# A change to a kernel

A Trainium2 kernel in raw Bass. Each change is traced through the code before it is run; then its result is given, and at the end why.

## The inputs

From the reference program:

~~~python
D_MODEL = 1024
BATCH = 1
SEQ = 512
DEPTH = 1
CHUNK = 64
ATT_HEADS = 8
ATT_KV_HEADS = 2
HEAD_DIM = 64
WINDOW = 128
WIN_CHUNKS = WINDOW // CHUNK
ATT_WIDTH = ATT_HEADS * HEAD_DIM
KV_WIDTH = ATT_KV_HEADS * HEAD_DIM
SSD_INNER = D_MODEL
SSD_HEAD_DIM = 64
SSD_HEADS = SSD_INNER // SSD_HEAD_DIM
SSD_GROUPS = 2
SSD_STATE = 64
CONV_WIDTH = 4
SSD_CONV_DIM = SSD_INNER + 2 * SSD_GROUPS * SSD_STATE
DT_MIN = 0.001
DT_MAX = 0.1
N_EXPERT_GROUPS = 4
EXPERTS_PER_GROUP = 8
N_EXPERTS = N_EXPERT_GROUPS * EXPERTS_PER_GROUP
TOP_K_INNER = 2
D_FF_EXPERT = 256
PLE_DIM = 256
LN_EPS = 1e-5
RMS_EPS = 1e-5
DN_ALPHA = (2 * DEPTH) ** 0.25
DN_BETA = (8 * DEPTH) ** -0.25
NEG_INF = -1e30
IN_PROJ_DIM = ATT_WIDTH + 2 * KV_WIDTH + SSD_INNER + SSD_CONV_DIM + SSD_HEADS + 2 * D_MODEL
kernel_name = 'hybrid_swa_ssd_hmoe_deepnorm'
~~~

The reference program's inputs, by name, type and shape:

~~~text
x: float32 [1, 512, 1024]
p: float32 [1, 1, 512, 256]
ln0_w: float32 [1024]
ln0_b: float32 [1024]
w_in: float32 [1, 1024, 5136]
b_gate: float32 [1, 2, 1024]
conv_w: float32 [1, 4, 1280]
conv_b: float32 [1, 1280]
dt_bias: float32 [1, 16]
a_log: float32 [1, 16]
d_skip: float32 [1, 16]
ssd_norm_w: float32 [1, 1024]
sinks: float32 [1, 8]
w_out_attn: float32 [1, 512, 1024]
w_out_ssd: float32 [1, 1024, 1024]
w_out: float32 [1, 1024, 1024]
ln1_w: float32 [1, 1024]
ln1_b: float32 [1, 1024]
w_router_group: float32 [1, 1024, 4]
b_router_group: float32 [1, 4]
w_router_expert: float32 [1, 1024, 32]
b_router_expert: float32 [1, 32]
w_exp_gate: float32 [1, 4, 8, 1024, 256]
w_exp_up: float32 [1, 4, 8, 1024, 256]
w_exp_down: float32 [1, 4, 8, 256, 1024]
w_ple: float32 [1, 256, 1024]
w_ple_gate: float32 [1, 1024, 1024]
b_ple_gate: float32 [1, 1024]
ln2_w: float32 [1, 1024]
ln2_b: float32 [1, 1024]
~~~

## The kernel

This version passes the check below. Parts that the changes do not touch are left out, as marked.

~~~python
from contextlib import ExitStack
import concourse.bass as bass
from concourse import mybir
ALU = mybir.AluOpType
ACT = mybir.ActivationFunctionType
F32 = mybir.dt.float32
F32R = mybir.dt.float32r
I32 = mybir.dt.int32
U32 = mybir.dt.uint32
AX = mybir.AxisListType
P = 128
D = 1024
S = 512
NT = S // P
KD = D // P
# ... lines 16 to 21 left out
NG, NPG, NE, FF = 4, 8, 32, 256
# ... lines 23 to 27 left out
SLOTS, SLOT = 12, 2048
CAP = 64
EXTRA = 2 * S // CAP - 1
PAIRS = NE // 2
MORE_PAIRS = (EXTRA + 1) // 2
LAST = PAIRS - 1
ROWS = (PAIRS + MORE_PAIRS) * 2 * CAP
ZERO_DMAS = ROWS // P // 2 + 1
PS = 256
# ... lines 37 to 65 left out
SLOT_OF = [seq % 4 for seq in range(PROJ)] + [0, 1, 2, 3, 4, 5, 0, 1, 8, 9]
# ... lines 67 to 71 left out
USED = uses()
FREED = USED[:PROJ - 4] + [USED[q] for q in (16, 17, 18, 19, 18, 19)] + [("pe_ya", KD)] * 2 + [("ys_read", 2), ("ys_read", 4)]
MOE_FREED = ([("pe_mix", 2 * NT)] * 2 + [("pe_ys", KD)] * 6 + [("pe_mix", 2 * NT)] * 2 + [("ys_read", KD)] * 2)
# ... lines 75 to 83 stand in the diff
    units = []
    def unit(key, banks, *free):
        units.append((key, banks, [(sems[n], v) for n, v in free]))
# ... lines 87 to 154 left out
    for kk in range(2):
        unit(("pT", kk), 1, ("pT_read", kk + 1))
    for i in range(NT):
        unit(("h1T", i), 2, ("h1T_read", i + 1))
# ... lines 159 to 170 stand in the diff
            at = key[1]
            continue
        if banks == 2:
# ... lines 174 to 176 left out
        for b in range(at, at + banks):
            for s, v in holder[b]:
                need[s.name] = (s, max(v, need.get(s.name, (s, 0))[1]))
# ... lines 180 to 190 stand in the diff
            return ctx.enter_context(nc.semaphore(name))
        with nc.sbuf_tensor("ring_r", [P, RING], F32R) as ring_r:
            with nc.sbuf_tensor("t_r", [P, 4096], F32R) as t_r:
                pass
            with nc.sbuf_tensor("arena_r", [P, ARENA], F32R) as arena_r:
                pass
        ring_words = ctx.enter_context(nc.sbuf_tensor("ring", [P, RING], F32))
        arena = ctx.enter_context(nc.sbuf_tensor("arena", [P, ARENA], F32))
        place = [0]
# ... lines 200 to 203 left out
        def at(base, n, parts=(0, P)):
            if base < RING:
                return ring_words[parts[0]:parts[0] + parts[1], base:base + n]
            return arena[parts[0]:parts[0] + parts[1], base - RING:base - RING + n]
        def shaped(base, pattern, rounded=False, **k):
            n = 1
            for v in k.values():
                n *= v
            if rounded:
                words = ring_r[:, base:base + n] if base < RING else arena_r[:, base - RING:base - RING + n]
            else:
                words = at(base, n)
            return words.rearrange(pattern, **k)
        R_RING = region(SLOTS * SLOT)
        R_T = region(4096)
        R_DT = region(2 * KD * 16)
        R_H, R_Z = region(4096), region(4096)
        R_X = region(5120)
        R_Y = region(2048)
        R_A = region(7168)
        ring = shaped(R_RING, "p (s k n) -> p s k n", s=SLOTS, k=KD, n=256)
        ringN = shaped(R_RING, "p (s k n) -> p s k n", s=SLOTS, k=2, n=D)
# ... lines 226 to 264 left out
        pT = shaped(R_X + 4096, "p (k t) -> p k t", k=2, t=S)
        pgw = [shaped(r, "p (k n) -> p k n", k=KD, n=PS) for r in (R_A + 3072, R_Y, R_Z, R_Z + SLOT)]
        wple = shaped(R_X + 2048, "p (k n) -> p k n", k=2, n=D)
        pgt = shaped(R_A + 6144, "p (b t) -> p b t", b=4, t=PS)
        h1_words = shaped(R_Z, "p (i n) -> p i n", i=NT, n=D)
        base = shaped(R_H, "p (i n) -> p i n", i=NT, n=D)
        h1 = shaped(R_Z, "p (i k n) -> p i k n", i=NT, k=KD, n=P)
        h1T = shaped(R_T, "p (i k t) -> p i k t", i=NT, k=KD, t=P)
        h1_again = shaped(R_Z, "p (i k n) -> p i k n", i=NT, k=KD, n=P)
        w_ln2, b_ln2 = at(R_T, D), at(R_T + D, D)
# ... lines 275 to 284 stand in the diff
        ident, upper, ones, upstrict = (at(region(P), P) for _ in range(4))
        par_rows = at(R_A, P, (0, 74))
        par = at(region(74), 74)
# ... lines 288 to 306 left out
        rv = [at(region(NT), NT) for _ in range(12)]
        iota_e = at(region(NE), NE)
        cnt = [at(R_A + 5888 + NE * j, NE) for j in range(6)]
        ctlf = at(region(EXTRA + 2), EXTRA + 2)
        second_half = shaped(R_A + 5120, "p (i r) -> p i r", i=NT, r=P)
        iota_c = at(R_DT, P)
        rowf = shaped(region(2 * NT), "p (i c) -> p i c", i=NT, c=2)
        mva = shaped(region(2 * NT), "p (i n) -> p i n", i=NT, n=2)
        sums = shaped(region(4 * NT), "p (i n) -> p i n", i=NT, n=4)
        row_id = at(region(PAIRS), PAIRS)
        row_of = at(region(2), 2)
        store_f = at(region(PAIRS), PAIRS)
        info = ctx.enter_context(nc.sbuf_tensor("info", [P, ROWS // P, 2], I32))
# ... lines 320 to 329 stand in the diff
        info_dram = nc.dram_tensor("row_info", [ROWS, 2], I32).ap()
        h1_dram = nc.dram_tensor("h1_rows", [S, D], F32).ap()
        slot_in = [sem(f"slot_in{s}") for s in range(SLOTS)]
# ... lines 333 to 344 left out
        s_consts = sem("consts")
# ... lines 346 to 355 left out
        s_eact_sb = sem("eact_sb")
        s_exp_done = sem("exp_done")
        s_fin_ready = sem("fin_ready")
        s_g_read = sem("g_read")
# ... lines 360 to 365 stand in the diff
        s_h_ready = sem("h_ready")
# ... lines 367 to 376 left out
        s_w_row = sem("w_row")
# ... lines 378 to 384 left out
        s_onehot_ready = sem("onehot_ready")
# ... lines 386 to 402 left out
        s_pe_pl = sem("pe_pl")
        s_pe_pt = sem("pe_pt")
        s_pe_q = sem("pe_q")
        s_pe_rk = sem("pe_rk")
# ... lines 407 to 421 left out
        s_pp_read = sem("pp_read")
        s_prob_ready = sem("prob_ready")
        s_pt_read = sem("pt_read")
        s_q_read = sem("q_read")
        s_rk_read = sem("rk_read")
        s_roots = sem("roots")
        s_last_normed = sem("last_normed")
        s_rows_ready = sem("rows_ready")
        s_rt_exp = sem("rt_exp")
        s_rt_read = sem("rt_read")
        s_sc_read = sem("sc_read")
        s_seg_read = sem("seg_read")
# ... lines 434 to 436 left out
        s_st_read = sem("st_read")
# ... lines 438 to 444 left out
        s_xT_mm = sem("xT_mm")
        s_xdec_ready = sem("xdec_ready")
        s_xdt_ready = sem("xdt_ready")
        s_xgT_sb = sem("xgT_sb")
        s_xt_read = sem("xt_read")
        s_yT_read = sem("yT_read")
# ... lines 451 to 454 left out
        s_y_mm = sem("y_mm")
        s_y_ready = sem("y_ready")
        s_ya_read = sem("ya_read")
# ... lines 458 to 461 left out
        s_zeroed = sem("zeroed")
# ... lines 463 to 477 stand in the diff
            return flat[:, 0:n]
        loads = stream_order(aps)
        wg = aps["w_exp_gate"].rearrange("l g e d f -> (l g e) d f")
        wu = aps["w_exp_up"].rearrange("l g e d f -> (l g e) d f")
        wd = aps["w_exp_down"].rearrange("l g e f d -> (l g e) f d")
# ... lines 483 to 487 left out
        def arrived(eng, seq):
            eng.wait_ge(slot_in[SLOT_OF[seq]], 16 * landings(SLOT_OF[seq], seq))
# ... lines 490 to 494 left out
        def expert_slot(parity, half, w):
            return 6 * parity + 3 * half + w
# ... lines 497 to 501 left out
        def _(sp):
# ... lines 503 to 506 left out
            for seq, parts in enumerate(loads):
                slot = SLOT_OF[seq]
                if seq >= 4:
                    name, value = FREED[seq - 4]
                    sp.wait_ge(sems[name], value)
                for src, rows, kind, columns in parts:
                    view = (ring if kind == "kn" else ringN)[rows, slot, :, columns]
                    sp.dma_start(view, src).then_inc(slot_in[slot], 16)
                if seq == 3:
# ... lines 516 to 519 left out
                    sp.dma_start(w_rt[:, :, NG:36], aps["w_router_expert"][0].rearrange("(p k) n -> p k n", p=P))\
                        .then_inc(s_wsmall_in, 16)
# ... lines 522 to 569 stand in the diff
                with sp.If(pairs > j):
                    sp.wait_ge(s_y_mm, j + LAST)
                    sp.wait_ge(s_pe_pl, 4 * NT)
                    sp.dma_start(h1_again, h1_dram.rearrange("(i p) (k n) -> p i k n", p=P, k=KD)).then_inc(s_h1_st, 16)
                    for half in range(2):
                        e = sp.value_load(ctl[0:1, bass.ds(j * 2 + half, 1)], min_val=0, max_val=NE - 1)
                        for w, t in ((0, wg), (1, wu)):
                            src = t[bass.ds(e, 1)].rearrange("a (p k) f -> p (a k) f", p=P)
                            slot = expert_slot(0, half, w)
                            sp.dma_start(ring[:, slot], src).then_inc(slot_in[slot], 16)
                        src = wd[bass.ds(e, 1)].rearrange("a (p k) n -> p (a k) n", p=P)
                        slot = expert_slot(0, half, 2)
                        sp.dma_start(ringN[:, slot], src).then_inc(slot_in[slot], 16)
                sp.nop()
        @block.gpsimd
        def _(pool):
            steps = [0]
            def link(ins):
                steps[0] += 1
                ins.then_inc(s_pool_step, 1)
                pool.wait_ge(s_pool_step, steps[0])
# ... lines 591 to 625 left out
            for dst, name in ((dt_bias, "dt_bias"), (a_row, "a_log"), (dskip, "d_skip"), (sink, "sinks"),
                              (rbias[:, 0:NG], "b_router_group"), (rbias[:, NG:36], "b_router_expert")):
                pool.dma_start(dst, aps[name].broadcast_to([P, dst.shape[1]])).then_inc(s_small_in, 16)
# ... lines 629 to 639 left out
            g.iota(iota_c, pattern=[[1, P]], base=0, channel_multiplier=0,
                   allow_small_or_imprecise_dtypes=True).then_inc(s_consts, 1)
            g.iota(row_id, pattern=[[2 * CAP, PAIRS]], base=0, channel_multiplier=1,
# ... lines 643 to 648 stand in the diff
            pool.dma_start(p_in, p_v).then_inc(s_p_in, 16)
# ... lines 650 to 656 stand in the diff
                        out=info_dram, out_offset=bass.IndirectOffsetOnAxis(ap=rowsU[:, 2 * i + c:2 * i + c + 1], axis=0),
                        in_=token_info[:, i, c, :], in_offset=None, bounds_check=ROWS - 1, oob_is_err=False)\
                        .then_inc(s_w_row, 16)
# ... lines 660 to 682 stand in the diff
                pool.wait_ge(s_y_act, p + 1)
                pool.wait_ge(s_y_dve, p + 1)
# ... lines 685 to 690 stand in the diff
            for c in range(2):
                for i in range(NT):
                    if c:
                        pool.wait_ge(y_gath[i], 16)
                    g.indirect_dma_start(
                        out=base[:, i, :], out_offset=None, in_=y_dram,
                        in_offset=bass.IndirectOffsetOnAxis(ap=rowsU[:, 2 * i + c:2 * i + c + 1], axis=0),
                        bounds_check=ROWS - 1, oob_is_err=True, compute_op=ALU.add).then_inc(y_gath[i], 16)
# ... lines 699 to 701 left out
        def _(pe):
            mm, tr = nc.tensor.matmul, nc.tensor.transpose
            def opened(key, n=512, banks=1):
# ... lines 705 to 710 stand in the diff
                o = opened(key, D, 2)
                for b in range(2):
                    t = mm(o[:, 512 * b:512 * b + 512], ones[0:1, :], ln_rows[:, D * j + 512 * b:D * j + 512 * b + 512],
# ... lines 714 to 716 left out
            tr(opened("par")[:, 0:74], par_rows, ident[0:74, 0:74]).then_inc(s_pe_par, 1)
# ... lines 718 to 945 left out
            for i in range(NT):
                pe.wait_ge(s_h1_ready, i + 1)
# ... lines 948 to 956 left out
            pe.wait_ge(s_wsmall_in, 16 * 4)
# ... lines 958 to 991 stand in the diff
                    flat = lambda t, a, b: t[:, a:b, :].rearrange("p i n -> p (i n)")
                    mm(o[:, 0:128], upstrict, flat(rw[0], 0, NT), start=True, stop=False)
# ... lines 994 to 999 stand in the diff
                    t = mm(o, h1_again[:, i, k, :], more_hot[:, i, :], start=(i == 0), stop=(i == NT - 1))
                return t
            def gate_up(former, parity, copied):
# ... lines 1003 to 1011 left out
                t.then_inc(s_gu_mm, 1)
# ... lines 1013 to 1026 left out
            def act_t(p, parity, before, signal):
                pe.wait_ge(s_eact_sb, p + 1)
# ... lines 1029 to 1038 left out
            def combine(rowsT, parity, i, signal):
                b0 = 4 + 2 * ((i + 1) % 2)
# ... lines 1041 to 1073 stand in the diff
                        for k in range(4):
                            t = gathered(psum[:, 2 + 5 * b, k * P:(k + 1) * P], 4 * b + k)
                        t.then_inc(s_xT_mm, 1)
# ... lines 1077 to 1081 left out
                    pe.wait_ge(s_y_act, j + LAST + 1)
                    pe.wait_ge(s_y_dve, j + LAST + 1)
# ... lines 1084 to 1104 left out
        def _(act):
# ... lines 1106 to 1258 left out
            def ple_tanh(n):
                act.wait_ge(s_pg_read, n + 1)
                A(pgt[:, n % 4, :], pgt[:, n % 4, :], ACT.Tanh, scale=0.5).then_inc(s_pg_tanh, 1)
            def rows_copy(p, buf, first):
                for b in range(2):
                    act.wait_ge(s_xT_mm, p * 2 + 1 + b)
                    src = bank(("xf", b)) if first else psum[:, 2 + 5 * b, :]
                    copy(xgT[buf][:, 4 * b:4 * b + 4, :], src.rearrange("p (k t) -> p k t", k=4)).then_inc(s_xgT_sb, 1)
            def hidden_tanh(p, u):
                act.wait_ge(s_gu_mm, p + 1)
                A(eth[:, u % 2, :], psum[:, u % 2, 0:FF], ACT.Tanh, scale=0.5).then_inc(s_tanh_sb, 1)
            def act_copy(turned, u, signal):
                act.wait_ge(*turned)
                copy(eactT[:, u % 2], psum[:, 3, 0:256].rearrange("p (k t) -> p k t", k=2)).then_inc(signal, 1)
# ... lines 1273 to 1275 left out
            def out_copy(made, stores, u, signal):
                act.wait_ge(*made)
# ... lines 1278 to 1300 stand in the diff
                    rows_copy(j + PAIRS, 0, False)
                    hidden_tanh(j + PAIRS, 0)
                    act_copy((s_aT_mm, j + LAST + 1), 0, s_aT_sb)
# ... lines 1304 to 1320 left out
        def _(dve):
            v = nc.vector
            steps, counts = [0], {}
            def link(ins):
                steps[0] += 1
                ins.then_inc(s_dve_step, 1)
                dve.wait_ge(s_dve_step, steps[0])
            def seen(s):
                counts[s.name] = counts.get(s.name, 0) + 1
                return counts[s.name]
# ... lines 1331 to 1664 left out
            dve.wait_ge(s_sel_ready, seen(s_sel_ready))
            dve.wait_ge(s_rt_exp, 2)
            link(v.tensor_reduce(rv[2], gl, AX.X, ALU.add))
            link(v.scalar_tensor_tensor(rv[7], rv[4], 1.0, rv[2], ALU.add, ALU.mult))
# ... lines 1669 to 1674 stand in the diff
                s = n // NT
                dve.wait_ge(s_pe_pl, n + 1)
                v.tensor_tensor(pgt[:, n % 4, :], ple_bank(n)[:, 0:PS], bple[:, PS * s:PS * (s + 1)], ALU.add)\
                    .then_inc(s_pg_read, 1)
                dve.wait_ge(s_pg_read, seen(s_pg_read))
            def ple_out(n):
                s, i = divmod(n, NT)
                dve.wait_ge(s_pg_tanh, n + 1)
                v.scalar_tensor_tensor(pgt[:, n % 4, :], pgt[:, n % 4, :], 1.0, ple_bank(n)[:, PS:2 * PS], ALU.add,
                                       ALU.mult).then_inc(s_pp_read, 1)
                dve.wait_ge(s_pp_read, seen(s_pp_read))
                dve.wait_ge(s_ah1_ready, i + 1)
                hs = slice(PS * s, PS * (s + 1))
                v.scalar_tensor_tensor(base[:, i, hs], pgt[:, n % 4, :], 0.5, base[:, i, hs], ALU.mult, ALU.add)\
# ... lines 1689 to 1713 stand in the diff
                link(v.tensor_copy(csum[1 - a][:, 0:d], csum[a][:, 0:d]))
# ... lines 1715 to 1736 stand in the diff
            pair_of = em[:, 0, 0:MORE_PAIRS]
            link(v.tensor_scalar(pair_of, iota_e[:, 0:MORE_PAIRS], 2.0, csum[:, NE - 1:NE], ALU.mult, ALU.subtract))
            link(v.tensor_scalar(pair_of, pair_of, 0.0, 0.0, ALU.is_lt, ALU.add, accum_out=ctlf[:, EXTRA + 1:EXTRA + 2]))
# ... lines 1740 to 1755 stand in the diff
                by_k = lambda t: t.rearrange("p (n k) -> p n k", k=2)
                e = eact_wide[:, u % 2]
# ... lines 1758 to 1764 stand in the diff
                local = ctlf[:, 0:2 * NT].rearrange("p (i c) -> p i c", c=2)
                v.tensor_scalar(local, rowf, float(offset), None, ALU.add).then_inc(s_weighted, 1)
                dve.wait_ge(s_weighted, former + 1)
                for c, to in enumerate((rows, second_half)):
                    for i in range(NT):
                        ins = v.scalar_tensor_tensor(to[:, i, :], iota_c[:, 0:P], local[:, i, c:c + 1],
                                                     rv[8 + c][:, i:i + 1].broadcast_to([P, P]), ALU.is_equal, ALU.mult)
                ins.then_inc(s_weighted, 1)
# ... lines 1773 to 1779 left out
            def out_half(made, stores, u, signal):
                dve.wait_ge(*made)
# ... lines 1782 to 1797 stand in the diff
                    dve.wait_ge(s_last_rows, 1)
# ... lines 1799 to 1804 stand in the diff
                    dve.wait_ge(s_more_added, j * 4 + 1)
# ... lines 1806 to 1808 left out
                    for c, to in enumerate((more_hot, second_half)):
                        v.tensor_tensor(to, iota_c.unsqueeze(1).broadcast_to([P, NT, P]),
                                        rowf[:, :, c:c + 1].broadcast_to([P, NT, P]), ALU.is_equal).then_inc(s_weighted, 1)
                    dve.wait_ge(s_weighted, j * 5 + 7)
                    v.tensor_tensor(more_hot, more_hot, second_half, ALU.add).then_inc(s_onehot_ready, 1)
                    v.tensor_scalar(rowf, rowf, -float(2 * CAP), None, ALU.add).then_inc(s_weighted, 1)
# ... lines 1815 to 1835 left out
def kernel(**inputs):
# ... lines 1837 to 1842 left out
    for name in _INS:
        a = _np.ascontiguousarray(inputs[name])
        arrays[f"in_{name}_dram"] = a
        aps[name] = nc.dram_tensor(f"in_{name}_dram", a.shape, _mybir.dt.from_np(a.dtype), kind="ExternalInput").ap()
# ... lines 1847 to 1850 left out
~~~

## The check

Each version is built for the chip and then run in the instruction-level simulator with its race detector on. The run must end, and the outputs must be finite and agree with the reference within bounds. A version can fail by a data race, a semaphore race, a deadlock, NaN or inf, wrong values, a read of memory that it has not written, or a refusal by the build. The simulator fills memory that was never written with NaN and refuses most reads of bytes that still belong to an earlier tile. The race detector takes semaphore waits and drains, with what follows from them, as order. Queue order serves between TensorE's matmuls and transposes, except in the row-tile case below; on another engine it does not order a compute instruction's write after an earlier compute instruction's read, whatever the distance. It also counts as data races, when nothing orders them, two engines on one PSUM bank and 32-partition quadrant, reads included; two matmuls from different row tiles of one tiling mode into one bank and quadrant; and two Pool instructions in which different Q7 cores both read or both write the same 16 partitions, the cores being counted from each operand's start partition. A wait on an engine's compute instruction covers its earlier compute instructions. Most reads of SBUF or PSUM bytes last written under another tensor's name are refused, padding included.

## Change 1, to the kernel above

~~~diff
--- before.py
+++ after.py
@@ -75,9 +75,15 @@
 RING = SLOTS * SLOT
 ARENA = 28512
 RANKS_AFTER = 1
-EARLY = 10
-LATE_FROM = 2
+FIRST_AFTER = 2
+EARLY = 5
 NO_TOKEN = 4 * ROWS
+FAR = 4 * ROWS
+LATE = {0: (((5, 1), (6, 0)), (), ((6, 1),)), 1: (((7, 0),), (), ((7, 1),))}
+LATE.update({p: (((6 + p, 0),), ((6 + p, 1),), ()) for p in range(2, 6)})
+LATE.update({p: (((12 + (p - 6) // 2, p % 2),), (), ()) for p in range(6, 14)})
+def ple_done(p, *places):
+    return [n for place in places for n, half in LATE.get(p, ((), (), ()))[place] if half]
 def gate_of(g):
     return g // 4 * 2 + g % 2, g % 4 // 2
 def psum_plan(sems):
@@ -159,12 +165,13 @@
         if i == 1:
             unit("rt", 1, ("rt_read", 1))
     for n in range(EARLY):
-        if n == EARLY - 1:
-            for b in range(2):
-                unit(("xf", b), 1, ("xgT_sb", b + 1))
         unit(("pl", n), 1, ("pp_read", n + 1))
         if n == RANKS_AFTER:
             unit("rk", 1, ("rk_read", 1))
+        if n == FIRST_AFTER:
+            unit("first", 1, ("first_read", 1))
+    for b in range(2):
+        unit(("xf", b), 1, ("xgT_sb", b + 1))
     place, holder, at = {}, [[] for _ in range(8)], 0
     for key, banks, free in units:
         if key[0] == "to":
@@ -180,11 +187,7 @@
             holder[b] = free
         place[key] = (at, list(need.values()))
         at += banks
-    last = {}
-    for b in range(8):
-        for s, v in holder[b]:
-            last[s.name] = (s, max(v, last.get(s.name, (s, 0))[1]))
-    return place, list(last.values())
+    return place, holder
 def block_kernel(nc, aps, out):
     with ExitStack() as ctx:
         def sem(name):
@@ -275,10 +278,11 @@
         eact_wide = shaped(R_X + 1024, "p (b k n) -> p b n k", b=2, k=2, n=P)
         eact = shaped(R_X + 1024, "p (b n) -> p b n", b=2, n=FF)
         eth = shaped(R_X + 1024 + 2 * FF, "p (b n) -> p b n", b=2, n=FF)
-        xg = [shaped(R_A + 3072 + D * b, "p (k n) -> p k n", k=KD, n=P) for b in range(2)]
-        xgT = [shaped(r, "p (k t) -> p k t", k=KD, t=P) for r in (R_X, R_A)]
-        eactT = shaped(R_A + 1024, "p (b k t) -> p b k t", b=2, k=2, t=P)
-        eout = shaped(R_Y, "p (b n) -> p b n", b=2, n=D)
+        xg = shaped(R_A, "p (k n) -> p k n", k=KD, n=P)
+        xgT = [shaped(r, "p (k t) -> p k t", k=KD, t=P) for r in (R_X, R_A + D)]
+        first_hot = [shaped(R_A + D + 512 * c, "p (i r) -> p i r", i=NT, r=P) for c in range(2)]
+        eactT = shaped(R_A + 5632, "p (b k t) -> p b k t", b=2, k=2, t=P)
+        eout = shaped(R_A + 3072, "p (b n) -> p b n", b=2, n=D)
         last_rows, last_rowsT = (shaped(R_X + 4096 + 512 * j, "p (i r) -> p i r", i=NT, r=P) for j in range(2))
         more_rows, more_rowsT = (shaped(R_T + 2048 + 512 * j, "p (i r) -> p i r", i=NT, r=P) for j in range(2))
         more_hot = shaped(R_T + 3072, "p (i r) -> p i r", i=NT, r=P)
@@ -320,10 +324,15 @@
         token_info = ctx.enter_context(nc.sbuf_tensor("token_info", [P, NT, 2, 2], I32))
         w_row = info[:, :, 0].bitcast(F32)
         row_info = info[:, :, :].rearrange("p q a -> p (q a)").bitcast(U32)
-        for c in range(2):
-            rv[8 + c] = token_info[:, :, c, 0].bitcast(F32)
         storeU = ctx.enter_context(nc.sbuf_tensor("storeU", [P, PAIRS], U32))
         rowsU = ctx.enter_context(nc.sbuf_tensor("rowsU", [P, 2 * NT], U32))
+        first_row = at(R_DT + P, NE)
+        above = at(R_DT + P + NE, S // CAP - 1)
+        first_w = at(R_DT + P + NE + 7, 1)
+        tokw = shaped(R_DT + P + NE + 8, "p (i c a) -> p i c a", i=NT, c=2, a=2)
+        for c in range(2):
+            rv[8 + c] = tokw[:, :, c, 0]
+        first_token = ctx.enter_context(nc.sbuf_tensor("first_token", [P, 1], U32))
         ctl = ctx.enter_context(nc.sbuf_tensor("ctl", [P, EXTRA + 2], I32))
         psum = ctx.enter_context(nc.psum_tensor("psum", [P, 8, 512], F32))
         y_dram = nc.dram_tensor("y_rows", [ROWS, D], F32).ap()
@@ -360,6 +369,7 @@
         s_gu_mm = sem("gu_mm")
         s_h1T_read = sem("h1T_read")
         s_h1_ready = sem("h1_ready")
+        s_first_read = sem("first_read")
         s_h1_st = sem("h1_st")
         s_store_ready = sem("store_ready")
         s_hT_read = sem("hT_read")
@@ -463,15 +473,15 @@
         sems = {x.name: x for x in (
             s_av_read, s_dtT_read, s_cb_act, s_cb_dve, s_conv_read, s_dt_read, s_g_read, s_h1T_read, s_h_ready, s_hT_read, s_xgT_sb,
             s_kv_read, s_mix_read, s_pT_read, s_par_read, s_pg_read, s_pp_read, s_pt_read, s_q_read,
-            s_rk_read, s_rt_read, s_sc_read, s_seg_read, s_st_read, s_xt_read, s_yT_read, s_ya_read,
+            s_rk_read, s_first_read, s_rt_read, s_sc_read, s_seg_read, s_st_read, s_xt_read, s_yT_read, s_ya_read,
             s_yd_read, s_yo_read, s_ys_read, s_z_read, s_pe_g, s_pe_kv, s_pe_mix,
             s_pe_q, s_pe_xbc, s_pe_ya, s_pe_ys, s_pe_z)}
         x_in = [sem(f"x_in{i}") for i in range(NT)]
         y_gath = [sem(f"y_gath{i}") for i in range(NT)]
         pgw_in = [sem(f"pgw_in{b}") for b in range(2)]
         y_st = [sem(f"y_st{b}") for b in range(2)]
-        xg_in = [sem(f"xg_in{b}") for b in range(2)]
-        plan, plan_last = psum_plan(sems)
+        s_xg_in = sem("xg_in")
+        plan, holders = psum_plan(sems)
         def bank(key, n=512, banks=1):
             b = plan[key][0]
             flat = psum[:, b:b + banks, :].rearrange("p b n -> p (b n)")
@@ -522,48 +532,43 @@
             w_pg = aps["w_ple_gate"][0].rearrange("(p k) n -> p k n", p=P)
             def gate_slice(s):
                 sp.dma_start(pgw[s], w_pg[:, :, PS * s:PS * (s + 1)]).then_inc(pgw_in[s % 2], 16)
-            def gate_up_weights(p):
+            def weights_in(p, places):
                 for half in range(2):
-                    for w, t in ((0, wg), (1, wu)):
+                    for w, t in ((0, wg), (1, wu), (2, wd)):
+                        if 3 * half + w not in places:
+                            continue
                         slot = expert_slot(p % 2, half, w)
                         if p < 2:
                             name, value = MOE_FREED[slot]
                             sp.wait_ge(sems[name], value)
-                        elif half == w == 0:
-                            sp.wait_ge(s_gu_mm, p - 1)
                         src = t[p * 2 + half].rearrange("(p k) f -> p k f", p=P)
-                        sp.dma_start(ring[:, slot], src).then_inc(slot_in[slot], 16)
-            def down_weights(p):
-                for half in range(2):
-                    slot = expert_slot(p % 2, half, 2)
-                    if p < 2:
-                        name, value = MOE_FREED[slot]
-                        sp.wait_ge(sems[name], value)
-                    elif half == 0:
-                        sp.wait_ge(s_y_mm, p - 1)
-                    src = wd[p * 2 + half].rearrange("(p k) n -> p k n", p=P)
-                    sp.dma_start(ringN[:, slot], src).then_inc(slot_in[slot], 16)
+                        sp.dma_start((ringN if w == 2 else ring)[:, slot], src).then_inc(slot_in[slot], 16)
             sp.wait_ge(s_pe_ya, KD)
             gate_slice(1)
+            weights_in(0, (2, 3, 4, 5))
+            weights_in(1, (0, 1))
             sp.wait_ge(s_ys_read, KD)
             gate_slice(0)
+            weights_in(1, (4, 5))
+            for i in range(NT - 1):
+                sp.wait_ge(s_h1_ready, i + 1)
+                sp.dma_start(h1_dram[i * P:(i + 1) * P], h1_words[:, i, :]).then_inc(s_h1_st, 16)
             sp.wait_ge(s_pe_mix, 2 * NT)
             sp.dma_start(wple, aps["w_ple"][0].rearrange("(k p) n -> p k n", p=P)).then_inc(s_wsmall_in, 16)
-            gate_up_weights(0)
-            down_weights(0)
-            for i in range(NT):
-                sp.wait_ge(s_h1_ready, i + 1)
-                sp.dma_start(h1_dram[i * P:(i + 1) * P], h1_words[:, i, :]).then_inc(s_h1_st, 16)
-            gate_up_weights(1)
+            weights_in(0, (0, 1))
+            sp.wait_ge(s_h1_ready, NT)
+            sp.dma_start(h1_dram[3 * P:4 * P], h1_words[:, 3, :]).then_inc(s_h1_st, 16)
+            weights_in(1, (2, 3))
             sp.wait_ge(s_h1_st, 16 * NT)
             sp.wait_ge(s_ah1_ready, NT)
             sp.wait_ge(s_pe_h1T, NT)
             gate_slice(2)
             gate_slice(3)
-            down_weights(1)
             for p in range(2, PAIRS):
-                gate_up_weights(p)
-                down_weights(p)
+                sp.wait_ge(s_gu_mm, p - 1)
+                weights_in(p, (0, 1, 3, 4))
+                sp.wait_ge(s_y_mm, p - 1)
+                weights_in(p, (2, 5))
             sp.wait_ge(s_ctl_ready, 1)
             pairs = sp.value_load(ctl[0:1, EXTRA + 1:EXTRA + 2], min_val=0, max_val=MORE_PAIRS)
             with sp.Fori(0, MORE_PAIRS) as j:
@@ -643,6 +648,12 @@
                    allow_small_or_imprecise_dtypes=True).then_inc(s_consts, 1)
             for c in range(2):
                 g.iota(token_info[:, :, c, 1], pattern=[[P, NT]], base=0, channel_multiplier=1).then_inc(s_consts, 1)
+                g.iota(tokw[:, :, c, 1], pattern=[[P, NT]], base=0, channel_multiplier=1,
+                       allow_small_or_imprecise_dtypes=True).then_inc(s_consts, 1)
+            g.iota(first_row, pattern=[[CAP, NE]], base=0, channel_multiplier=0,
+                   allow_small_or_imprecise_dtypes=True).then_inc(s_consts, 1)
+            g.iota(above, pattern=[[CAP, S // CAP - 1]], base=CAP, channel_multiplier=0,
+                   allow_small_or_imprecise_dtypes=True).then_inc(s_consts, 1)
             g.iota(row_of, pattern=[[-CAP, 2]], base=0, channel_multiplier=1,
                    allow_small_or_imprecise_dtypes=True).then_inc(s_consts, 1)
             pool.wait_ge(s_pe_yT, NT)
@@ -650,7 +661,17 @@
             pool.wait_ge(s_pe_ys, KD)
             for dst, name, landed in ((A1w, "ln1_w", s_ln_in), (A1b, "ln1_b", s_ln_in), (bple, "b_ple_gate", s_bple_in)):
                 pool.dma_start(dst, aps[name].broadcast_to([P, D])).then_inc(landed, 16)
-            pool.wait_ge(s_rows_ready, 2)
+            def rows_fetched(p):
+                pool.wait_ge(s_xT_mm, 2 * p)
+                tokens = row_info[:, 2 * p + 1:2 * p + 2] if p else first_token[:, :]
+                g.indirect_dma_start(
+                    out=xg.rearrange("p k n -> p (k n)"), out_offset=None, in_=h1_dram,
+                    in_offset=bass.IndirectOffsetOnAxis(ap=tokens, axis=0),
+                    bounds_check=S - 1, oob_is_err=False).then_inc(s_xg_in, 16)
+            pool.wait_ge(s_h1_st, 16 * NT)
+            pool.wait_ge(s_first_read, 1)
+            rows_fetched(0)
+            pool.wait_ge(s_rows_ready, 1)
             for i in range(NT):
                 for c in range(2):
                     g.indirect_dma_start(
@@ -660,23 +681,11 @@
             pool.wait_ge(s_w_row, 16 * 2 * NT)
             pool.dma_start(info[:, :, :], info_dram.rearrange("(q p) a -> p q a", p=P),
                            allow_slow_non_contiguous=True).then_inc(s_w_row, 16)
-            def rows_fetched(p):
-                if p >= 2:
-                    pool.wait_ge(s_xT_mm, 2 * (p - 1))
-                g.indirect_dma_start(
-                    out=xg[p % 2].rearrange("p k n -> p (k n)"), out_offset=None, in_=h1_dram,
-                    in_offset=bass.IndirectOffsetOnAxis(ap=row_info[:, 2 * p + 1:2 * p + 2], axis=0),
-                    bounds_check=S - 1, oob_is_err=False).then_inc(xg_in[p % 2], 16)
-            pool.wait_ge(s_pe_pl, NT)
-            pool.wait_ge(s_h1_st, 16 * NT)
             pool.wait_ge(s_w_row, 16 * 2 * NT + 16)
-            rows_fetched(0)
             rows_fetched(1)
             pool.wait_ge(s_store_ready, 1)
             for p in range(LAST):
-                if p + 2 <= LAST:
-                    rows_fetched(p + 2)
-                else:
+                if p == LAST - 1:
                     pool.wait_ge(s_pe_pl, 4 * NT)
                     for dst, name in ((w_ln2, "ln2_w"), (b_ln2, "ln2_b")):
                         pool.dma_start(dst, aps[name].broadcast_to([P, D])).then_inc(s_ln_in, 16)
@@ -685,6 +694,8 @@
                 g.indirect_dma_start(
                     out=y_dram, out_offset=bass.IndirectOffsetOnAxis(ap=storeU[:, p:p + 1], axis=0), in_=eout[:, p % 2, :],
                     in_offset=None, bounds_check=ROWS - 1, oob_is_err=False).then_inc(y_st[p % 2], 16)
+                if p + 2 <= LAST:
+                    rows_fetched(p + 2)
             for parity in range(2):
                 pool.wait_ge(y_st[parity], 16 * (PAIRS // 2 - parity))
             pool.wait_ge(s_base_ready, 4 * NT)
@@ -705,6 +716,10 @@
                 for s, v in plan[key][1]:
                     pe.wait_ge(s, v)
                 return bank(key, n, banks)
+            def freed(*banks):
+                for b in banks:
+                    for s, v in holders[b]:
+                        pe.wait_ge(s, v)
             pe.wait_ge(s_consts, 4)
             pe.wait_ge(s_ln0_in, 32)
             for j, key in enumerate(("ln0_w", "ln0_b")):
@@ -958,34 +973,38 @@
             pe.wait_ge(s_pT_read, 2)
             def ple_bank(n):
                 return bank(("pl", n)) if n < EARLY else psum[:, 6, :]
-            def ple_gate(n, ks):
+            def ple_half(n, half):
                 s, i = divmod(n, NT)
-                pe.wait_ge(pgw_in[s % 2], 16 * (s // 2 + 1))
-                for k in ks:
+                if half == 0:
+                    pe.wait_ge(pgw_in[s % 2], 16 * (s // 2 + 1))
+                    if n == EARLY:
+                        freed(6)
+                    elif n > EARLY:
+                        pe.wait_ge(s_pp_read, n)
+                for k in range(4 * half, 4 * half + 4):
                     mm(ple_bank(n)[:, 0:PS], h1T[:, i, k, :], pgw[s][:, k, :], start=(k == 0), stop=(k == KD - 1))
-            def ple_in(n):
-                s, i = divmod(n, NT)
-                for k in range(2):
-                    t = mm(ple_bank(n)[:, PS:2 * PS], pT[:, k, i * P:(i + 1) * P], wple[:, k, PS * s:PS * (s + 1)],
-                           start=(k == 0), stop=(k == 1))
-                t.then_inc(s_pe_pl, 1)
-            def rows_turned_in(p, first):
-                pe.wait_ge(xg_in[p % 2], 16 * (p // 2 + 1))
+                if half:
+                    for k in range(2):
+                        t = mm(ple_bank(n)[:, PS:2 * PS], pT[:, k, i * P:(i + 1) * P], wple[:, k, PS * s:PS * (s + 1)],
+                               start=(k == 0), stop=(k == 1))
+                    t.then_inc(s_pe_pl, 1)
+            def rows_turned_in(p):
+                pe.wait_ge(s_xg_in, 16 * p + 16)
                 for b in range(2):
-                    if first:
+                    if p == 0:
                         o = opened(("xf", b))
                     else:
                         pe.wait_ge(s_xgT_sb, 2 * p - 1 + b)
+                        if p == 1:
+                            freed(2 + 5 * b)
                         o = psum[:, 2 + 5 * b, :]
                     for k in range(4):
-                        t = tr(o[:, k * P:(k + 1) * P], xg[p % 2][:, 4 * b + k, :], ident)
+                        t = tr(o[:, k * P:(k + 1) * P], xg[:, 4 * b + k, :], ident)
                     t.then_inc(s_xT_mm, 1)
             for n in range(EARLY):
-                if n == EARLY - 1:
-                    rows_turned_in(0, True)
                 opened(("pl", n))
-                ple_gate(n, range(KD))
-                ple_in(n)
+                ple_half(n, 0)
+                ple_half(n, 1)
                 if n == RANKS_AFTER:
                     pe.wait_ge(s_sel_ready, 1)
                     o = opened("rk", 160)
@@ -994,6 +1013,15 @@
                     mm(o[:, 32:128], ones, flat(upto, 0, NT - 1), start=False, stop=True)
                     t = mm(o[:, 128:160], ones, flat(upto, NT - 1, NT), start=True, stop=True)
                     t.then_inc(s_pe_rk, 1)
+                if n == FIRST_AFTER:
+                    pe.wait_ge(s_onehot_ready, 2)
+                    o = opened("first", 2)
+                    for i in range(NT):
+                        for c in range(2):
+                            t = mm(o, first_hot[c][:, i, :], tokw[:, i, c, :], start=(i == c == 0), stop=(i == NT - 1 and c == 1))
+                    t.then_inc(s_pe_rk, 1)
+            rows_turned_in(0)
+            ple_half(EARLY, 0)
             sides = [slice(half * CAP, (half + 1) * CAP) for half in range(2)]
             def gathered(o, k):
                 for i in range(NT):
@@ -1041,33 +1069,37 @@
                 for b in range(2):
                     t = mm(psum[:, b0 + b, :], rowsT[:, i, :], eout[:, parity, 512 * b:512 * b + 512], start=True, stop=True)
                 t.then_inc(signal, 1)
-            for s, v in plan_last:
-                pe.wait_ge(s, v)
             for p in range(PAIRS):
                 q = p // 2
+                after_gate, after_act, after_down = LATE.get(p, ((), (), ()))
+                if p < 2:
+                    freed(p)
                 gate_up(q, p % 2, 2 * p + 2)
+                for n, half in after_gate:
+                    ple_half(n, half)
+                if 0 < p < LAST:
+                    rows_turned_in(p + 1)
                 if p == LAST:
                     break
-                rows_turned_in(p + 1, False)
-                late = EARLY + (p - LATE_FROM) // 2
-                late = late if p >= LATE_FROM and late < 4 * NT else None
-                if late is not None:
-                    if p % 2 == 0:
-                        pe.wait_ge(s_pp_read, late)
-                    ple_gate(late, range(4 * (p % 2), 4 * (p % 2) + 4))
+                if p == 0:
+                    freed(3, 4, 5)
                 act_t(p, p % 2, p, s_aT_mm)
-                if late is not None and p % 2:
-                    ple_in(late)
+                for n, half in after_act:
+                    ple_half(n, half)
                 if p == LAST - 1:
                     pe.wait_ge(s_last_rows, 1)
                     rows_turned(last_rows, s_last_rows)
                 down(p, q, p % 2, (s_aT_sb, p + 1), s_y_mm)
+                for n, half in after_down:
+                    ple_half(n, half)
+                if p == 0:
+                    rows_turned_in(1)
             pe.wait_ge(s_last_rows, 3)
             pe.wait_ge(s_ctl_ready, 1)
             pairs = pe.value_load(ctl[0:1, EXTRA + 1:EXTRA + 2], min_val=0, max_val=MORE_PAIRS)
             with pe.Fori(0, MORE_PAIRS) as j:
                 with pe.If(pairs > j):
-                    pe.wait_ge(s_onehot_ready, j + 1)
+                    pe.wait_ge(s_onehot_ready, j + 3)
                     pe.wait_ge(s_h1_st, j * 16 + 16 * NT + 16)
                     for b in range(2):
                         pe.wait_ge(s_xgT_sb, j * 2 + 2 * PAIRS - 1 + b)
@@ -1278,23 +1310,27 @@
                 if not (isinstance(stores, int) and stores == 0):
                     act.wait_ge(y_st[u % 2], stores)
                 copy(eout[:, u % 2, 0:512], psum[:, 4, :]).then_inc(signal, 1)
-            for n in range(EARLY):
-                if n == EARLY - 1:
-                    rows_copy(0, 0, True)
+            for n in range(EARLY - 1):
                 ple_tanh(n)
+            rows_copy(0, 0, True)
+            ple_tanh(EARLY - 1)
             for p in range(PAIRS):
                 q = p // 2
                 hidden_tanh(p, p % 2)
+                if 0 < p < LAST:
+                    rows_copy(p + 1, (p + 1) % 2, False)
                 if p == LAST:
                     break
-                rows_copy(p + 1, (p + 1) % 2, False)
                 act_copy((s_aT_mm, p + 1), p % 2, s_aT_sb)
-                late = EARLY + (p - LATE_FROM) // 2
-                if p >= LATE_FROM and p % 2 and late < 4 * NT:
-                    ple_tanh(late)
+                for n in ple_done(p, 0, 1):
+                    ple_tanh(n)
                 if p == LAST - 1:
                     rows_turned(last_rowsT, (s_last_rows, 2), s_last_rows)
                 out_copy((s_y_mm, p + 1), 16 * q, p % 2, s_y_act)
+                for n in ple_done(p, 2):
+                    ple_tanh(n)
+                if p == 0:
+                    rows_copy(1, 1, False)
             pairs = act.value_load(ctl[0:1, EXTRA + 1:EXTRA + 2], min_val=0, max_val=MORE_PAIRS)
             with act.Fori(0, MORE_PAIRS) as j:
                 with act.If(pairs > j):
@@ -1669,6 +1705,7 @@
             link(v.reciprocal(rv[7], rv[7]))
             link(v.tensor_scalar(rv[8], rv[7], 0.5, None, ALU.mult))
             link(v.tensor_tensor(rv[9], rv[8], rv[4], ALU.mult))
+            link(v.tensor_copy(token_info[:, :, :, 0].bitcast(F32), tokw[:, :, :, 0]))
             def ple_bank(n):
                 return bank(("pl", n)) if n < EARLY else psum[:, 6, :]
             def ple_sum(n):
@@ -1689,25 +1726,37 @@
                     .then_inc(s_base_ready, 1)
                 dve.wait_ge(s_base_ready, seen(s_base_ready))
             dve.wait_ge(s_bple_in, 16)
-            for n in range(RANKS_AFTER + 1):
-                ple_sum(n)
+            ple_sum(0)
             dve.wait_ge(s_pe_rk, 1)
-            rk = bank("rk", 160)
-            rank, count = t4, cnt[0]
-            link(v.tensor_copy(rank, rk[:, 0:128].rearrange("p (i n) -> p i n", i=NT)))
-            v.tensor_copy(count, rk[:, 128:160])\
-                .then_inc(s_rk_read, 1)
-            dve.wait_ge(s_rk_read, seen(s_rk_read))
-            dve.wait_ge(s_consts, 9)
+            dve.wait_ge(s_consts, 13)
+            ranks, count = bank("rk", 128).rearrange("p (i n) -> p i n", i=NT), bank("rk", 160)[:, 128:160]
+            per_e = lambda r: r.unsqueeze(1).broadcast_to([P, NT, NE])
+            oh12, both = (shaped(R_A + 5120 + NT * NE * j, "p (c i n) -> p c i n", c=2, i=NT, n=NE) for j in (1, 3))
+            def rows_by_choice(out):
+                link(v.tensor_tensor(t5, t5, ranks, ALU.add))
+                link(v.tensor_tensor(t5, t5, per_e(first_row), ALU.add))
+                link(v.tensor_tensor(both, oh12, t5.unsqueeze(1).broadcast_to([P, 2, NT, NE]), ALU.mult))
+                link(v.tensor_reduce(out.rearrange("p i c -> p c i"), both, AX.X, ALU.add))
+            link(v.tensor_scalar(t5, ranks, float(CAP), float(FAR), ALU.is_ge, ALU.mult))
+            rows_by_choice(rowf)
+            for c in range(2):
+                v.tensor_tensor(first_hot[c], iota_c.unsqueeze(1).broadcast_to([P, NT, P]),
+                                rowf[:, :, c:c + 1].broadcast_to([P, NT, P]), ALU.is_equal).then_inc(s_onehot_ready, 1)
+            ple_sum(1)
+            ple_out(0)
+            more, csum = cnt[1], [cnt[2], cnt[3]]
+            steps_over = both.rearrange("p c i n -> p (c i n)")[:, 0:NE * (S // CAP - 1)].rearrange("p (e b) -> p e b", e=NE)
+            link(v.tensor_tensor(steps_over, count.unsqueeze(2).broadcast_to([P, NE, S // CAP - 1]),
+                                 above.unsqueeze(1).broadcast_to([P, NE, S // CAP - 1]), ALU.is_gt))
+            link(v.tensor_reduce(more, steps_over, AX.X, ALU.add))
             for half in range(2):
                 q = slice(half * CAP, (half + 1) * CAP)
-                ins = v.tensor_tensor(store_f[q], count[q, half:NE:2], row_of[q, half:half + 1].broadcast_to([CAP, PAIRS]),
-                                      ALU.is_gt)
-                link(ins)
-            more, csum = cnt[1], [cnt[2], cnt[3]]
-            link(v.tensor_scalar(more, count, float(CAP), None, ALU.is_gt))
-            for b in range(2, S // CAP):
-                link(v.scalar_tensor_tensor(more, count, float(CAP * b), more, ALU.is_gt, ALU.add))
+                link(v.tensor_tensor(store_f[q], count[q, half:NE:2], row_of[q, half:half + 1].broadcast_to([CAP, PAIRS]),
+                                     ALU.is_gt))
+            dve.wait_ge(s_pe_rk, 2)
+            link(v.tensor_copy(first_w, bank("first", 1)))
+            v.tensor_copy(first_token[:, :], bank("first", 2)[:, 1:2]).then_inc(s_first_read, 1)
+            dve.wait_ge(s_first_read, seen(s_first_read))
             link(v.tensor_copy(csum[0], more))
             a = 0
             for d in (1, 2, 4, 8, 16):
@@ -1715,22 +1764,17 @@
                 link(v.tensor_tensor(csum[1 - a][:, d:NE], csum[a][:, d:NE], csum[a][:, 0:NE - d], ALU.add))
                 a = 1 - a
             csum = csum[a]
-            first_row, jump = cnt[4], cnt[5]
-            link(v.tensor_scalar(first_row, iota_e, float(CAP), None, ALU.mult))
+            jump = cnt[5]
             link(v.tensor_tensor(jump, csum, more, ALU.subtract))
             link(v.tensor_scalar(jump, jump, float(NE - 1), float(CAP), ALU.add, ALU.mult))
             link(v.tensor_tensor(jump, jump, first_row, ALU.subtract))
-            per_e = lambda r: r.unsqueeze(1).broadcast_to([P, NT, NE])
-            link(v.tensor_scalar(t5, rank, float(CAP), None, ALU.is_ge))
-            link(v.tensor_tensor(t5, t5, per_e(jump), ALU.mult))
-            link(v.tensor_tensor(rank, rank, t5, ALU.add))
-            link(v.tensor_tensor(rank, rank, per_e(first_row), ALU.add))
-            rows2 = rowsU[:, :].rearrange("p (i c) -> p i c", c=2)
-            for c, oh in ((0, oh1), (1, oh2)):
-                link(v.tensor_tensor(t5, rank, oh, ALU.mult))
-                link(v.tensor_reduce(rowf[:, :, c], t5, AX.X, ALU.add))
-                v.tensor_copy(rows2[:, :, c], rowf[:, :, c]).then_inc(s_rows_ready, 1)
-                dve.wait_ge(s_rows_ready, seen(s_rows_ready))
+            link(v.scalar_tensor_tensor(t5, ranks, float(CAP), per_e(jump), ALU.is_ge, ALU.mult))
+            rows_by_choice(rowf)
+            v.tensor_copy(rowsU[:, :], rowf.rearrange("p i c -> p (i c)")).then_inc(s_rows_ready, 1)
+            dve.wait_ge(s_rows_ready, seen(s_rows_ready))
+            link(v.tensor_scalar(store_f, store_f, -float(4 * ROWS), float(4 * ROWS), ALU.mult, ALU.add))
+            link(v.tensor_tensor(store_f, store_f, row_id, ALU.add))
+            v.tensor_copy(storeU[:, :], store_f).then_inc(s_store_ready, 1)
             for j in range(EXTRA + 1):
                 link(v.tensor_scalar(em[:, 0, :], csum, float(j), 0.0, ALU.is_le, ALU.add, accum_out=ctlf[:, j:j + 1]))
             link(v.tensor_scalar(ctlf[:, 0:EXTRA + 1], ctlf[:, 0:EXTRA + 1], float(NE - 1), None, ALU.min))
@@ -1740,16 +1784,10 @@
             v.tensor_copy(ctl[:, :], ctlf)\
                 .then_inc(s_ctl_ready, 1)
             dve.wait_ge(s_ctl_ready, seen(s_ctl_ready))
-            link(v.tensor_scalar(store_f, store_f, -float(4 * ROWS), float(4 * ROWS), ALU.mult, ALU.add))
-            link(v.tensor_tensor(store_f, store_f, row_id, ALU.add))
-            v.tensor_copy(storeU[:, :], store_f).then_inc(s_store_ready, 1)
-            for n in range(EARLY):
-                if RANKS_AFTER < n:
-                    ple_sum(n)
-                if n >= RANKS_AFTER:
-                    ple_out(n - RANKS_AFTER)
-            for n in range(EARLY - RANKS_AFTER, EARLY):
-                ple_out(n)
+            for n in range(2, EARLY):
+                ple_sum(n)
+                ple_out(n - 1)
+            ple_out(EARLY - 1)
             def hidden(p, u):
                 dve.wait_ge(s_tanh_sb, p + 1)
                 hg, hu = psum[:, u % 2, 0:FF], psum[:, u % 2, FF:2 * FF]
@@ -1758,7 +1796,7 @@
                 v.scalar_tensor_tensor(e, by_k(eth[:, u % 2, :]), 1.0, by_k(hg), ALU.add, ALU.mult).then_inc(s_eact_a, 1)
                 dve.wait_ge(s_eact_a, p + 1)
                 if isinstance(p, int) and p < LAST:
-                    v.scalar_tensor_tensor(e, e, w_row[:, p:p + 1], by_k(hu), ALU.mult, ALU.mult).then_inc(s_eact_sb, 1)
+                    v.scalar_tensor_tensor(e, e, w_row[:, p:p + 1] if p else first_w, by_k(hu), ALU.mult, ALU.mult).then_inc(s_eact_sb, 1)
                 else:
                     v.tensor_tensor(e, e, by_k(hu), ALU.mult).then_inc(s_eact_sb, 1)
             def rows_weighted(rows, offset, former, signal):
@@ -1782,16 +1820,16 @@
                 if not (isinstance(stores, int) and stores == 0):
                     dve.wait_ge(y_st[u % 2], stores)
                 v.tensor_copy(eout[:, u % 2, 512:1024], psum[:, 5, :]).then_inc(signal, 1)
-            dve.wait_ge(s_w_row, 16 * 2 * NT + 16)
             for p in range(PAIRS):
                 q = p // 2
+                if p == 1:
+                    dve.wait_ge(s_w_row, 16 * 2 * NT + 16)
                 hidden(p, p % 2)
                 if p == LAST:
                     break
-                late = EARLY + (p - LATE_FROM) // 2
-                if p >= LATE_FROM and p % 2 and late < 4 * NT:
-                    ple_sum(late)
-                    ple_out(late)
+                for n in ple_done(p, 0, 1):
+                    ple_sum(n)
+                    ple_out(n)
                 if p == LAST - 1:
                     dve.wait_ge(s_pe_pl, 4 * NT)
                     rows_weighted(last_rows, -2 * CAP * LAST, 0, s_last_rows)
@@ -1799,6 +1837,9 @@
                     v.tensor_scalar(rowf, rowf, -float(2 * CAP * PAIRS), None, ALU.add).then_inc(s_weighted, 1)
                     v.tensor_copy(rv[11], rv[8]).then_inc(s_more_added, 1)
                 out_half((s_y_mm, p + 1), 16 * q, p % 2, s_y_dve)
+                for n in ple_done(p, 2):
+                    ple_sum(n)
+                    ple_out(n)
             pairs = dve.value_load(ctl[0:1, EXTRA + 1:EXTRA + 2], min_val=0, max_val=MORE_PAIRS)
             with dve.Fori(0, MORE_PAIRS) as j:
                 with dve.If(pairs > j):
~~~

### Trace

1. The diff, hunk by hunk.
- Constants: EARLY goes 10→5; FIRST_AFTER, FAR, LATE and `ple_done` are new.
- PSUM plan: "first" is added, "xf" comes after all "pl", and holders are returned per bank.
- SBUF: xg becomes a single buffer at R_A; xgT[1] and first_hot go to R_A+1024, eactT to R_A+5632, eout to R_A+3072.
- Small tensors: first_row, above, first_w and tokw go in R_DT; first_token is new.
- Semaphores: s_first_read and s_xg_in are new.
- SP: expert weights are loaded by place, and the h1 stores move.
- Pool: four more iotas; rows_fetched(0) runs early through first_token, and later fetches follow the stores.
- PE: `freed`, `ple_half`, the "first" matmuls, and late PLE halves.
- ACT and DVE: matching reordering. DVE reads the ranks directly from PSUM, and its copies of rank and count go.

2. SBUF overlaps, in words from R_A. xg is 0..1023. xgT[1] and first_hot share 1024..2047. eout is 3072..5119, the same range as pgw[0]. `oh12` is 5248..5503 and `both` 5504..5759. eactT is 5632..6143, over part of `both` and over cnt (5888..6079). Does eout destroy gate slice 0? Slice 0 serves n=0..3, all issued on PE before `down(0)`, and both eout copies wait for s_y_mm 1. Closed. Does eactT hit live csum words? ACT writes it after s_aT_mm 1, and `act_t` waits for s_eact_sb 1, which DVE issues after its last csum work. Closed. first_hot is read by PE before `rows_turned_in(0)`, and ACT writes xgT[1] after s_xT_mm 3. Closed.

3. R_DT has 2*8*16 = 256 words. iota_c takes 0..127, first_row 128..159, above 160..166, first_w 167, tokw 168..183. It fits. The iota increments added are 2+1+1 = 4, and DVE's wait goes 9→13, which agrees. PE reads tokw after s_onehot_ready 2, which DVE raises after that wait. The placement of oh1, oh2 and t5 is in lines left out.

4. SP weights. Slots 2..5 and 6,7 wait for pe_ys; 10,11 for ys_read; 0,1 and 8,9 for pe_mix, as MOE_FREED lists by slot. At p=2 the wait is s_gu_mm ≥ 1 for gate and up slots and s_y_mm ≥ 1 for down slots, so pair 0 has used both. At p=15 both waits are 14, meaning pair 13 is done. Each slot still gets one load per pair. Closed. The h1 stores number four, so s_h1_st reaches 64 before slice 2 overwrites R_Z.

5. Single xg. Pool's rows_fetched(1) waits for s_xT_mm 2, which is after the turn of p=0. A middle trip: fetch 5 follows store 3 and waits for s_xT_mm 10; PE reaches 10 at the end of `rows_turned_in(4)`, in iteration 3, before `act_t(3)` and `down(3)`. PE then needs s_xg_in 96 in iteration 4. The last, fetch 15, follows store 13. No cycle here.

6. PLE during p=0. EARLY=5, and before the loop PE issues `ple_half(EARLY, 0)`, that is (5,0). `LATE[0]` gives after_gate = (5,1),(6,0), after_act empty, after_down = (6,1). PE order for p=0 is therefore gate_up, (5,1), (6,0), then `act_t(p, p % 2, p, s_aT_mm)`.
Half (6,0) has half == 0 and n=6 > EARLY, so PE executes `pe.wait_ge(s_pp_read, n)` with value 6. s_pp_read counts `ple_out` calls, and its sixth increment is ple_out(5).
Can ple_out(5) happen? It begins with `dve.wait_ge(s_pg_tanh, n + 1)`, value 6, raised by ple_tanh(5). ACT's p=0 order is `hidden_tanh`, then `act_copy((s_aT_mm, p + 1), ...)`, which waits for s_aT_mm ≥ 1, and only then `for n in ple_done(p, 0, 1): ple_tanh(n)`, where ple_done(0,0,1) = [5]. Before the loop ACT does only tanh 0..4.
s_aT_mm 1 comes from act_t(0), which PE issues after the (6,0) wait. PE waits for DVE's ple_out(5), DVE for ACT's tanh 5, ACT for PE's act_t(0). The cycle is closed, whatever the timing.

7. Is the same true on other trips? At p=1, (7,0) waits for s_pp_read 7; ple_out(6) follows out_half(0) and tanh 6 follows out_copy(0), both reachable without anything later from PE. At p=2, (8,0) waits for 8, and 7 is finished in iteration 1. At p=6, (12,0) waits for 12, and 11 is finished in iteration 5. Only p=0 puts the completion of one n and the opening of the next before act_t.

8. The removed rank copy. It carried `.then_inc(s_rk_read, 1)` and the matching DVE wait. The plan still has `unit("rk", 1, ("rk_read", 1))`. Does a new line raise it? The new reads of `ranks` and `count` use `link`, which raises s_dve_step; the other new increments on DVE are s_onehot_ready, s_first_read, s_rows_ready and s_store_ready. No printed line raises s_rk_read. In the earlier version the removed copy was what the plan's value 1 and `seen` counted, so an unseen earlier increment would have satisfied that guard too soon.
Who waits on it? After rk come pl2, first, pl3, pl4, xf0, xf1: six one-bank units over eight banks, so rk's bank is not taken again and holder keeps (rk_read, 1). Together the calls `freed(6)`, `freed(0)`, `freed(3, 4, 5)`, `freed(1)` and, for rows_turned_in(1), `freed(2 + 5 * b)` cover all eight banks. The one that names rk's bank waits for ever. The exact bank depends on omitted allocation lines, but each of the eight is asked for.

9. Does PE get as far as these waits? "first" waits for s_onehot_ready 2, raised by DVE after ple_sum(0) and the ranks. s_first_read then releases Pool's fetch 0, and rows_turned_in(0) follows pl4; xf1 needs only s_pp_read 1. ACT does tanh 0..3, then rows_copy(0), then tanh 4. Nothing blocks earlier.
Is there a race on the way? DVE reads the rank bank while PE writes only other planned banks, and later users of that bank stand behind the `freed` guard. Operands: each new DVE op takes at most one PSUM input, and the "first" matmul has K=128, M=128 and N=2 in one bank. No refusal appears.

10. Weighing. Two stalls are certain on every schedule: the s_rk_read wait with no increment (step 8), met at `freed(6)`, `freed(0)` or a later `freed` depending on the bank; and the PE–DVE–ACT cycle at ple_half(6,0) in p=0 (step 6), which needs no omitted line. Both lie in the same stretch and end the same way, and no race or bad read was found before them. The forecast is a hang at the start of the expert loop.

Verdict before the run: it deadlocks (chance of passing: 3 in 100).

### Result

The version deadlocked.

~~~text
DeadlockException: Deadlock detected!
simulate(): machine quiescent with 36 timeline(s) still parked — deadlock:
  core 0 I-169: parked on SemWait { wait: SyncWait { sync_type: semaphore, id: 139, ant_name: Some("gu_mm"), wait_mode: sem_ge_imm, wait_value: Some(1), wait_reg: None }, receive_overhead_ns: 0 }
  core 0 I-3159: parked on SemWait { wait: SyncWait { sync_type: semaphore, id: 206, ant_name: Some("rk_read"), wait_mode: sem_ge_imm, wait_value: Some(1), wait_reg: None }, receive_overhead_ns: 29 }
  core 0 I-4638: parked on SemWait { wait: SyncWait { sync_type: semaphore, id: 139, ant_name: Some("gu_mm"), wait_mode: sem_ge_imm, wait_value: Some(1), wait_reg: None }, receive_overhead_ns: 8 }
[cut]
~~~

## Trying a fix

Step 8 found it: `rk_read`, wanted at 1, has no increment; both `gu_mm` waits for 1 show `gate_up(0)` unsignalled. The message is cut. The repair must signal after the last `ranks` read, and also break step 6's cycle, not yet reached, by moving (6, 0) behind `act_t(0)`.

~~~diff
--- before.py
+++ after.py
@@ -80,5 +80,5 @@
 NO_TOKEN = 4 * ROWS
 FAR = 4 * ROWS
-LATE = {0: (((5, 1), (6, 0)), (), ((6, 1),)), 1: (((7, 0),), (), ((7, 1),))}
+LATE = {0: (((5, 1),), ((6, 0),), ((6, 1),)), 1: (((7, 0),), (), ((7, 1),))}
 LATE.update({p: (((6 + p, 0),), ((6 + p, 1),), ()) for p in range(2, 6)})
 LATE.update({p: (((12 + (p - 6) // 2, p % 2),), (), ()) for p in range(6, 14)})
@@ -1773,5 +1773,6 @@
             v.tensor_copy(rowsU[:, :], rowf.rearrange("p i c -> p (i c)")).then_inc(s_rows_ready, 1)
             dve.wait_ge(s_rows_ready, seen(s_rows_ready))
-            link(v.tensor_scalar(store_f, store_f, -float(4 * ROWS), float(4 * ROWS), ALU.mult, ALU.add))
+            v.tensor_scalar(store_f, store_f, -float(4 * ROWS), float(4 * ROWS), ALU.mult, ALU.add).then_inc(s_rk_read, 1)
+            dve.wait_ge(s_rk_read, seen(s_rk_read))
             link(v.tensor_tensor(store_f, store_f, row_id, ALU.add))
             v.tensor_copy(storeU[:, :], store_f).then_inc(s_store_ready, 1)
~~~

The new increment follows the second `rows_by_choice`, the last reader of `ranks`; `count` was read before. DVE reaches it needing only `s_pe_rk` 2, which PE raises earlier. With (6, 0) after `act_t(0)`, ACT can copy and run tanh 5, so `s_pp_read` reaches 6; `ple_done` keeps its lists. The count of `s_rk_read` stays 1. The remaining risk is a space overlap in left-out placements, hidden so far by the hang. Chance of passing: 77 in 100.

The patched version passed the check.

The run confirms the two edits together; neither was run alone, and the patched version was not run on a chip. The patch cures the fault. It gives up (6, 0) as PE work ahead of `act_t(0)`. The forecast's "needing only `s_pe_rk` 2" is false: before that point DVE also waits for `s_consts` 13 and, in `ple_sum(1)` and `ple_out(0)`, for `s_pe_pl` 2, `s_pg_tanh` 1 and `s_ah1_ready` 1.

## Why change 1 failed

A wait for 1 on a semaphore that nothing raises never ends; the rule is in the code. Before the change, the copy of `count`, the last read of the bank, raised the semaphore itself. A chip would hang too (not run); the Trainium skill's page "Debugging Trainium Hangs" names unsatisfiable semaphore waits as a cause.

The cycle has its own rule: no engine may wait for work that needs its own later instructions. Late halves formerly began at p = 2, and each n was finished a trip before the next opened.

The trace in hindsight. The forecast was right. Step 8 decided it, finding that "No printed line raises s_rk_read". Its words on the removed rank copy, "It carried `.then_inc(s_rk_read, 1)`", are wrong in one point: the copy of `count` that followed the rank copy carried the increment.

Step 10 left the place open between "`freed(6)`, `freed(0)` or a later `freed`". The result narrows this: `gu_mm` is still short of 1, so PE likely stopped before the first `gate_up` finished, at one of the first two. The cycle of step 6 was then never reached, so step 10's "Two stalls are certain on every schedule" is too strong: either alone would stop PE, and a run meets only the first. It follows from the printed order but no run shows it, and the patched version does not have it. Steps 8 and 9 rested on left-out allocation lines for the banks, including "xf1 needs only s_pp_read 1".

To carry over. When a change removes an instruction that raised a semaphore, look for that semaphore in tables of waits such as a PSUM plan, and check that the last read, or an instruction ordered after it, still raises it. When work is split across engines by a schedule table, walk each engine's order on every trip whose entry differs, the first included, to see that no wait needs work queued behind it.
